# A change to a kernel

A Trainium2 kernel in raw Bass. Each change is traced through the code before it is run; then its result is given, and at the end why.

## The inputs

From the reference program:

~~~python
D_MODEL = 1024
BATCH = 1
SEQ = 512
DEPTH = 1
DEC_BATCH = 8
DEC_SEQ = 4
PAST_LEN = 1024
PAGE_SIZE = 128
A_HEADS = 8
A_DK = 128
A_DV = 128
A_CHUNK = 32
B_HEADS = 8
B_KV_HEADS = 2
B_HEAD_DIM = 128
B_GROUP = B_HEADS // B_KV_HEADS
IDX_HEADS = 4
IDX_DIM = 64
TOPK_MAX = 256
Q_BLOCK = 64
N_BUCKETS = 32
MAX_DISTANCE = 128
PEER_HEADS = 8
N_KEYS = 128
N_EXPERTS = N_KEYS * N_KEYS
PEER_DKEY = 256
PEER_HALF = PEER_DKEY // 2
PEER_TOPK = 16
PEER_BLOCK = 256
ALPHA = (2.0 * DEPTH) ** 0.25
BETA = (8.0 * DEPTH) ** -0.25
LN_EPS = 1e-5
RMS_EPS = 1e-6
IN_SIZES = (A_HEADS * A_DK, A_HEADS * A_DK, A_HEADS * A_DV, A_HEADS * A_DV,
            B_HEADS * B_HEAD_DIM, B_KV_HEADS * B_HEAD_DIM, B_KV_HEADS * B_HEAD_DIM,
            IDX_HEADS * IDX_DIM, IDX_DIM, IDX_HEADS, D_MODEL, D_MODEL)
IN_WIDTH = sum(IN_SIZES)
kernel_name = 'hybrid_hgrn2_dsa_peer_step'
F32 = jnp.float32
~~~

The reference program's inputs, by name, type and shape:

~~~text
x_prompt: float32 [1, 512, 1024]
x_sample: float32 [8, 4, 1024]
cache_k: float32 [1, 80, 128, 2, 128]
cache_v: float32 [1, 80, 128, 2, 128]
cache_kidx: float32 [1, 80, 128, 64]
state_hgrn: float32 [1, 8, 8, 128, 128]
page_table: int32 [8, 8]
c_prompt: float32 [1, 1024]
c_sample: float32 [8, 1024]
w_ada: float32 [1, 1024, 6144]
b_ada: float32 [1, 6144]
w_in: float32 [1, 1024, 8004]
lb_param: float32 [2, 1024]
a_gnorm: float32 [1, 128]
t5_table: float32 [32, 8]
w_out: float32 [1, 1024, 1024]
ln1_g: float32 [1, 1024]
ln1_b: float32 [1, 1024]
w_peer_q: float32 [1, 1024, 2048]
peer_sub_keys: float32 [1, 2, 128, 128]
peer_u: float32 [1, 16384, 1024]
peer_v: float32 [1, 16384, 1024]
ln2_g: float32 [1, 1024]
ln2_b: float32 [1, 1024]
~~~

## The kernel

This version passes the check below. Parts that the changes do not touch are left out, as marked.

~~~python
import math
from dataclasses import dataclass
from contextlib import ExitStack
import numpy as np
import concourse.bass as bass
from concourse import mybir
F32 = mybir.dt.float32
U32 = mybir.dt.uint32
I32 = mybir.dt.int32
ALU = mybir.AluOpType
ACT = mybir.ActivationFunctionType
AX = mybir.AxisListType
P = 128
D = 1024
KD = D // P
SEQ = 512
TILES = SEQ // P
NB, NS = 8, 4
ST = NB * NS
N = SEQ + ST
PAST, PAGE = 1024, 128
PAGES = PAST // PAGE
H = 8
# ... lines 24 to 32 left out
COLS = {"qa": 0, "fa": 1024, "ia": 2048, "ga": 3072, "qb": 4096, "kv": 5120, "ix": 5632, "gate_a": 5956, "gate_b": 6980}
WIN = 8004
SH1, SC1, G1, SH2, SC2, G2 = range(6)
PH, PK, TOPK = 8, 128, 16
GROUP = 2
# ... lines 38 to 41 left out
def dap(ap, offset, pattern):
    return bass.AP(ap.tensor, ap.offset + offset, pattern)
def constants():
# ... lines 45 to 50 left out
    c["ident"] = np.eye(P)
# ... lines 52 to 54 left out
    own = (s // NS == t // NS)
# ... lines 56 to 61 left out
    keep[SEQ::NS] = 0
    c["keep"] = np.tile(keep, (P, 1))
    c["ownseq"] = np.arange(ST)[:, None] // NS == np.arange(NB)[None]
# ... lines 65 to 67 left out
    key = np.concatenate([np.arange(PAST), PAST + np.arange(ST) % NS])
    oh = [(np.arange(32)[:, None] == bucket(PAST + i - key)[None]) for i in range(NS)]
    c["t5s"] = np.concatenate(oh, 0)
    row = np.arange(P)
    c["rowq"] = (row[:, None] // 32 == (row[None] // GQ) % NS)
    c["expand"] = (np.arange(ST)[:, None] == row[None] // GQ)
    c["fold"] = (row[:, None] % ST == np.arange(ST)[None])
    c["iota16"] = np.tile(np.arange(TOPK), (P, 1))
    c["iotap"] = row[:, None]
# ... lines 77 to 80 left out
    def step(self, ins, sem=None):
        sem = sem or self.chain
# ... lines 83 to 86 left out
def program(nc, a, o):
# ... lines 88 to 92 left out
    stores = {name: nc.alloc_semaphore(name) for name in ("p_out", "r_out0", "r_out1", "r_out2", "r_out3", "x_cst", "e_out")}
    stores.update({f"s_wb{i}": nc.alloc_semaphore(f"s_wb{i}") for i in range(3)})
    def sem(name):
        if name in stores:
            return stores[name]
        live.append(nc.alloc_semaphore(name))
        return live[-1]
# ... lines 100 to 110 left out
    PS = es.enter_context(nc.psum_tensor("PS", [P, 8 * 512], F32))
    def bank(i, w=512, p=P, off=0):
        return PS[0:p, 512 * i + off:512 * i + off + w]
    mod_d = nc.dram_tensor("mod_d", [1 + NB, 6 * D], F32, kind="Internal").ap()
# ... lines 115 to 122 left out
    ident = place("ident", [P, P])
# ... lines 124 to 169 left out
    def load_w_in(sp, n):
        name, off, w = chunks[n]
        src = dap(a["w_in"], COLS[name] + off, [[WIN, P], [P * WIN, KD], [1, w]])
        sp.dma_start(wb[:, n % WR, :, 0:w], src).then_inc(s_wb[n % WR], 16)
    s_c, s_x, s_id, s_ba = sem("s_c"), sem("s_x"), sem("s_id"), sem("s_ba")
    s_wa = [sem(f"s_wa{k}") for k in range(KD)]
    m_ct, m_ctready, m_ps, m_row, m_tr, m_xt, m_h, m_ha, m_chain, m_modT = (sem(f"m_{k}") for k in
        ("ct", "ctready", "ps", "row", "tr", "xt", "h", "ha", "chain", "modT"))
    groups = [slice(32 * j, 32 * j + 1 + NB) for j in range(4)]
    seq3 = lambda ap: ap.rearrange("p (b i) -> p b i", i=NS)
    with nc.Block() as block:
# ... lines 181 to 203 left out
        def _(pe):
            pe.wait_ge(s_id, 16)
            pe.wait_ge(s_c, 32)
            for k in range(KD):
                last = nc.tensor.transpose(bank(0, 9, P, 16 * k), c9[:, P * k:P * k + P], ident[0:9, 0:9])
# ... lines 209 to 221 left out
            def flips(k):
# ... lines 223 to 225 left out
                for t in range(TILES):
                    nc.tensor.transpose(bank(4 + k % 2, P, P, P * t), xt[:, t, P * k:P * k + P], ident[:, :])
                nc.tensor.transpose(bank(6 + k % 2, ST), xt[0:ST, TILES, P * k:P * k + P], ident[0:ST, 0:ST]).then_inc(m_xt, 1)
            flips(0)
            flips(1)
            for j in range(4):
                pe.wait_ge(m_row, j + 1)
                for i in range(4):
                    last = nc.tensor.transpose(bank((0, 2, 3, 1)[j], 9, P, 16 * i), modr[groups[j], 0, P * i:P * i + P], ident[groups[j], groups[j]])
# ... lines 235 to 238 left out
        def _(act):
            act.dma_start(ident[:, :], a["ident"]).then_inc(s_id, 16)
# ... lines 241 to 259 left out
        def _(dve):
# ... lines 261 to 267 left out
            c.step(nc.vector.tensor_tensor(lbp[:, :, :], lbp[:, :, :], lbm[:, 2, :].unsqueeze(1).to_broadcast([P, 2, H]), ALU.subtract), m_sm)
# ... lines 269 to 278 left out
            for j in range(4):
                src = bank((0, 2, 3, 1)[j], 64).rearrange("p (k c) -> p k c", c=16)[:, :, 0:9]
                c.step(nc.vector.tensor_copy(modT[:, 4 * j:4 * j + 4, :], src))
            c.step(nc.vector.tensor_scalar(modT[:, KD:2 * KD, :], modT[:, KD:2 * KD, :], 1.0, None, ALU.add), m_modT)
            by_seq = lambda j: modT[:, j, 1:9].unsqueeze(2).to_broadcast([P, NB, NS])
# ... lines 284 to 294 left out
    for n, (name, off, _) in enumerate(chunks):
# ... lines 296 to 301 left out
        elif name in ("qa", "fa"):
# ... lines 303 to 305 left out
    rows_of = [next(n for n, x in enumerate(chunks) if x[0] == "kv"), len(chunks) - 2, len(chunks) - 1]
# ... lines 307 to 312 left out
    unit_of = {(name, chunks[n][1] // 512, j): u for u, (n, name, j) in enumerate(units)}
    unit_of[("ix", 0, 0)] = next(u for u, x in enumerate(units) if x[1] == "ki")
# ... lines 315 to 318 left out
    with nc.Block() as block:
        @block.sync
        def _(sp):
# ... lines 322 to 326 left out
            for j, po in enumerate(("k_prompt", "v_prompt")):
# ... lines 328 to 335 left out
            for j, src, name in ((1, gb0, "gate_b"), (2, qb0, "qb"), (3, ga0, "gate_a")):
                if name == "gate_a":
                    sp.wait_ge(p_sgused, 2)
                else:
                    for half in range(2):
                        u = unit_of[(name, half, 0)]
                        sp.wait_ge(p_free[u % SLOTS], u // SLOTS + 1)
                sp.dma_start(dap(mix_d, j * P * H * N, [[2 * P, P], [P * 2 * P, H // 2], [1, 2 * P]]),
                             src[:, :, :].rearrange("p (a b) w -> p a (b w)", b=2)).then_inc(p_mix, 16)
            sp.wait_ge(p_modr, 8)
            for j in range(4):
                sp.dma_start(dap(mod_d, 512 * j, [[6 * D, 1 + NB], [2048, 3], [1, 512]]), modr[groups[j], :, :]).then_inc(p_modout, 16)
            sp.wait_ge(p_kvS, 1)
            for j, so in enumerate(("k_sample", "v_sample")):
# ... lines 350 to 363 left out
        def _(pe):
# ... lines 365 to 371 left out
            for u, (n, kind, j) in enumerate(units):
# ... lines 373 to 387 left out
                if kind == "kw":
                    pe.wait_ge(p_kiw, 1)
                    for t in range(TILES + 1):
                        m = P if t < TILES else ST
                        last = nc.tensor.transpose(bank(b0, ID + IH, m, KWCOL * t), kiw[:, P * t:P * t + m], ident[0:ID + IH, 0:ID + IH])
                    last.then_inc(p_unit, 1)
                    continue
                if kind == "sample":
                    for k in range(KD):
                        for g, c in enumerate(rows_of):
# ... lines 398 to 401 left out
                for k in range(KD):
# ... lines 403 to 406 left out
                    else:
                        m = ID + IH if kind == "ki" else P
                        lo = 256 if kind == "ki" else m * j
                        for half in range(2):
                            last = nc.tensor.matmul(bank(b0 + half, N // 2, m), w[:, lo:lo + m],
                                                    hT[:, k, N // 2 * half:N // 2 * (half + 1)], **fl)
                last.then_inc(p_unit, 1)
        def src(u, p=P, w=N):
# ... lines 415 to 420 left out
        def _(act):
            c = Counts(act, p_achain)
            for u, (n, kind, j) in enumerate(units):
                if kind not in ("qa", "ga", "fa", "gate_a", "gate_b"):
                    continue
                half = chunks[n][1] // 512
                h = 4 * half + j
                four = slice(4 * half, 4 * half + 4)
# ... lines 429 to 431 left out
                if kind == "qa":
                    nc.scalar.activation(tok2(q_s[:, h, :]), src(u), ACT.Silu).then_inc(free, 1)
                elif kind == "ga":
                    nc.scalar.activation(ga0[:, four, :], ps4, ACT.Silu).then_inc(free, 1)
                elif kind == "fa":
                    nc.scalar.activation(tok2(sn_s[:, h, :]), src(u), ACT.Sigmoid, scale=-1.0).then_inc(free, 1)
                elif kind == "gate_b":
                    nc.scalar.activation(gb0[:, four, :], ps4, ACT.Sigmoid).then_inc(free, 1)
                else:
                    nc.scalar.activation(sg[:, half, :, :], ps4, ACT.Sigmoid).then_inc(p_sg, 1)
                    act.wait_ge(p_sg, half + 1)
                    act.sem_inc(free, 1)
        @block.vector
        def _(dve):
            c = Counts(dve, p_chain)
            for u, (n, kind, j) in enumerate(units):
# ... lines 448 to 454 left out
                half = chunks[n][1] // 512
                free = p_free[u % SLOTS]
                if kind == "gate_a":
                    v = unit_of[("ga", half, 0)]
                    dve.wait_ge(p_free[v % SLOTS], v // SLOTS + 1)
                    dve.wait_ge(p_sg, half + 1)
                    four = ga0[:, 4 * half:4 * half + 4, :]
                    nc.vector.tensor_tensor(four, four, sg[:, half, :, :], ALU.mult).then_inc(p_sgused, 1)
                    continue
                dve.wait_ge(p_unit, u + 1)
                if kind == "qb":
                    nc.vector.tensor_scalar(qb0[:, 4 * half:4 * half + 4, :], bank(2 * (u % SLOTS)).rearrange("p (h t) -> p h t", t=P),
                                            float(P) ** -0.5, None, ALU.mult).then_inc(free, 1)
                elif kind == "qi":
                    nc.vector.tensor_copy(tok2(qi_s[:, j, :]), src(u)).then_inc(free, 1)
                elif kind == "ki":
                    c.step(nc.vector.tensor_copy(tok2(kiw[:, :]), src(u, ID + IH)), p_kiw)
                    nc.vector.tensor_copy(tok2(ki_s[0:ID, :]), src(u, ID)).then_inc(free, 1)
                elif kind == "ia":
                    nc.vector.tensor_copy(v_s[:, j, 512 * half:512 * half + 512], src(u, P, 512)).then_inc(free, 1)
                elif kind == "kv":
                    c.step(nc.vector.tensor_copy(kv_s[:, j, :], src(u, P, 512)), p_kvdone)
# ... lines 477 to 528 left out
    def recurrence(r, buf, banks, mg_out, head0, carried):
# ... lines 530 to 544 left out
        def keys_out(act, n):
            act.wait_ge(r["kdp"], n + 1)
            nc.scalar.activation(buf(n).kd[:, :, :], bank(banks(n)[0]).rearrange("p (i k) -> p i k", k=P), ACT.Copy).then_inc(r["kdt"], 1)
# ... lines 548 to 556 left out
        def decay(dve, c, n):
# ... lines 558 to 560 left out
            c.step(nc.vector.tensor_tensor(runs(b.ab), runs(b.bc)[:, :, CH - 1:CH].to_broadcast([P, NCH, CH]), runs(b.bc), ALU.subtract), r["d"])
        def scaled(dve, c, n):
            b, h = buf(n), head0(n)
            c.step(nc.vector.tensor_tensor(b.sn, b.sn, lbm[:, 1, h:h + 4].unsqueeze(2).to_broadcast([P, 4, P]), ALU.mult))
# ... lines 565 to 569 left out
        def masked(dve, c, n):
            shape = [P, 4, P // CH, CH]
            dve.wait_ge(r["kdp"], n + 1)
            c.step(nc.vector.tensor_tensor(buf(n).scm[:, :].rearrange("p (i c s) -> p i c s", c=P // CH, s=CH),
                                           bank(banks(n)[1], P).rearrange("p (i s) -> p i s", s=CH).unsqueeze(2).to_broadcast(shape),
                                           cmask[:, :].rearrange("p (c s) -> p c s", s=CH).unsqueeze(1).to_broadcast(shape), ALU.mult), r["scm"])
# ... lines 576 to 591 left out
        def scores(pe, n):
# ... lines 593 to 599 left out
            for i in range(4):
                last = nc.tensor.transpose(bank(A, P, P, P * i), b.ab[:, P * i:P * i + P], ident[:, :])
# ... lines 602 to 650 left out
    def first_buffers(g):
# ... lines 652 to 654 left out
        ab, bc, eb, ke = (one(name, i) for i, name in enumerate(("ab", "bc", "eb", "ke")))
# ... lines 656 to 668 left out
    by_seq = lambda ap: ap.rearrange("p (b t) -> p b t", t=NS)
# ... lines 670 to 675 left out
    with nc.Block() as block:
        @block.sync
        def _(sp):
# ... lines 679 to 698 left out
            for t in range(1, TILES):
                for j, src in enumerate((q_s, sn_s)):
                    sp.dma_start(dap(rec_d, (2 * (t - 1) + j) * P * H * P, [[H * P, P], [P, H], [1, P]]), src[:, :, P * t:P * t + P]).then_inc(r_spill, 16)
# ... lines 702 to 736 left out
        def _(pool):
            pool.wait_ge(r_own, 16)
            for h in range(H):
                if h >= 2:
                    pool.wait_ge(q_dss, 2 * (h - 1))
                nc.gpsimd.tensor_tensor(vm[:, h % 2, :, :], v_s[0:ST, TILES, P * h:P * h + P].unsqueeze(1).to_broadcast([ST, NB, P]),
                                        ownseq[:, :].unsqueeze(2).to_broadcast([ST, NB, P]), ALU.mult).then_inc(q_vm, 1)
        @block.scalar
        def _(act):
# ... lines 746 to 758 left out
            def queries(d):
# ... lines 760 to 765 left out
                nc.scalar.activation(main, bank(late_bank(d), 3 * P).rearrange("p (t w) -> p t w", w=P), ACT.Copy, scale=sc).then_inc(l_ev, 1)
                at = 6 * P + ST * i
                nc.scalar.activation(lstage[:, e % 3, at:at + ST], bank(late_bank(d), ST, P, 3 * P), ACT.Copy, scale=sc).then_inc(l_ev, 1)
# ... lines 769 to 774 left out
            nc.scalar.activation(kdS[:, :, :], PS[0:ST, 512 * 5:512 * 7].rearrange("p (h k) -> p h k", k=P), ACT.Copy).then_inc(q_kdt, 1)
# ... lines 776 to 789 left out
        def _(dve):
            c = Counts(dve, r_chain)
            dve.wait_ge(r_in, 32)
            c.step(nc.vector.tensor_copy(by_head(keepS[:, :]), keep[:, SEQ:N].unsqueeze(1).to_broadcast([P, H, ST])))
# ... lines 794 to 798 left out
            c.step(nc.vector.tensor_tensor(by_seq(abS[:, :]), by_seq(bcS[:, :])[:, :, NS - 1:NS].to_broadcast([P, H * NB, NS]), by_seq(bcS[:, :]),
                                           ALU.subtract), q_d)
            rec.scaled(dve, c, 1)
            c.step(nc.vector.tensor_tensor(snS, snS, lbm[:, 1, :].unsqueeze(2).to_broadcast([P, H, ST]), ALU.mult))
# ... lines 803 to 809 left out
            def sample(h):
# ... lines 811 to 814 left out
                last = by_seq(ebS[:, ST * h:ST * h + ST])[:, :, NS - 1:NS].to_broadcast([P, NB, P])
# ... lines 816 to 823 left out
            c.step(nc.vector.tensor_tensor(by_head(scmS[:, :]), by_head(bank(7, H * ST, ST, 256)), smask[:, :].unsqueeze(1).to_broadcast([ST, H, ST]), ALU.mult), q_scm)
# ... lines 825 to 834 left out
        def _(pe):
# ... lines 836 to 854 left out
            for h in range(H):
                last = nc.tensor.transpose(bank(5, P, ST, P * h), abS[:, ST * h:ST * h + ST], ident[:, :])
# ... lines 857 to 872 left out
            def sample_outputs(h):
                pe.wait_ge(r_s0[h % 4], 16 * (h // 4 + 1))
                nc.tensor.matmul(bank(7, ST, P, ST * h), v_s[0:ST, TILES, P * h:P * h + P], scmS[:, ST * h:ST * h + ST], start=True, stop=False)
                for b in range(NB):
                    last = nc.tensor.matmul(bank(7, NS, P, ST * h + NS * b), s0[:, h % 4, b, :], qS[:, h, NS * b:NS * b + NS],
# ... lines 878 to 907 left out
    JALL = TILES * PH * TOPK + JS
    NG = JALL // GROUP
    PT = PH * TOPK
    GT = PT // GROUP
    HT = GT // 2
    GS = P // ST
    DR = 8
    widths = [P * (t + 1) for t in range(TILES)]
    rowsof = lambda t: P if t < TILES else ST
    SPAN = lambda b0, lo, hi, p=P: PS[0:p, 512 * b0 + lo:512 * b0 + hi]
# ... lines 918 to 929 left out
    i16 = fresh("i16", [P, 2 * PH, TOPK], U32)
    w16 = fresh("w16", [P, 2 * PH, TOPK])
    vrows = fresh("vrows", [P, 512])
# ... lines 933 to 956 left out
    cand = cf("cand", [P, PH, TOPK * TOPK])
    oneh = sb("oneh", [P, PT, TOPK], F32, where["cf"])
    vec2 = sb("vec2", [P, 3, D], F32, where["cf"])
    i16f = cf("i16f", [P, 2 * PH, TOPK])
# ... lines 961 to 965 left out
    zs = cf("zs", [P, 2, PH])
# ... lines 967 to 1054 left out
    u_vec, u_x, u_yr, u_var, u_std, u_xn, u_one, u_h2, u_tr, u_h2T, u_qc, u_s, u_sc, u_top, u_xst, u_hst, u_pch = (sem(f"u_{k}") for k in
# ... lines 1056 to 1058 left out
    e_sp, e_ir = sem("e_sp"), sem("e_ir")
    e_dot, e_act, e_wts, e_dg, e_vdone, e_ff, e_var, e_std, e_fin, e_out, e_ids, e_g, e_ex, e_gn, e_egs, e_fl = (sem(f"e_{k}") for k in
        ("dot", "act", "wts", "dg", "vdone", "ff", "var", "std", "fin", "out", "ids", "g", "ex", "gn", "egs", "fl"))
    s_in, s_w, s_pad0, s_pad, s_qp, s_new, s_ixm, s_relS, s_relw, s_fold, s_foldr, s_sels, s_sl, s_max, s_exp, s_norm, s_tr, s_spT, s_merge = (
        sem(f"s_{k}") for k in ("in", "w", "pad0", "pad", "qp", "new", "ixm", "relS", "relw", "fold", "foldr", "sels", "sl", "max",
                                "exp", "norm", "tr", "spT", "merge"))
    s_kx = [sem(f"s_kx{i}") for i in range(NB)]
    s_kv = [sem(f"s_kv{i}") for i in range(3)]
    s_kvu, s_t5 = sem("s_kvu"), sem("s_t5")
    kv_slot = lambda n: kv2 if n % 3 == 2 else kvr[:, n % 3, :, :]
    key_slot = lambda b: kxa[:, b, :, :] if b < NB // 2 else kxb[:, b - NB // 2, :, :]
    z_ga, t_ga, b_ht, b_ev, b_mul = (sem(f"{k}") for k in ("z_ga", "t_ga", "b_ht", "b_ev", "b_mul"))
    b_sp = [sem(f"b_sp{i}") for i in range(3)]
# ... lines 1072 to 1077 stand in the diff
    E0 = D0 // 2
    spilled = [e for e in range(E0, PAIRS) if not is_raw(e)]
    nth_spill = {e: sum(1 for x in spilled if x % 3 == e % 3 and x <= e) for e in spilled}
    nth_mul = {e: (e - PAIRS // 2) // 2 + 1 for e in range(PAIRS // 2, PAIRS)}
    def late_chunk(d):
        e = d // 2
        if e < PAIRS // 2:
            return d
        return 16 + 8 * (e % 2) + 2 * ((e - PAIRS // 2) // 2) + d % 2
# ... lines 1087 to 1094 left out
    def put(first, per, *steps):
        for i, s in enumerate(steps):
            beats[first + int(i / per)].append(s)
# ... lines 1098 to 1103 left out
    def tile_steps(t):
        idx = [("idx", t, h) for h in range(IH)] if t else []
        tops = [("top", t, r) for r in range(KSEL_P // 8)] if t else []
        return idx, tops + [("sel", t, 0)], [("y", t, c) for c in range(KD)], [("query", t, n) for n in range(2 * PH + 2)]
# ... lines 1108 to 1111 left out
    for n, st_ in enumerate(q0):
# ... lines 1113 to 1120 left out
    put(-1, 1e9, *s0_, *att(0), *y0, *norms(0), ("flip", 0, 0), ("h2r", 0, 0), ("h2r", 1, 0), *mixed_in, ("rec", 0, 0), *tail0,
        ("spread", 0, 0), ("spread", 0, 1), ("rec", 1, 0))
    put(0, 0.8, *lates)
    REC_AT = ((-1, 0), (-1, 1), (34, 36), (45, 50), (73, 83), (92, 97))
    for t, b in ((1, 10), (2, 52), (3, 106)):
        ix, tp, ys, qs = tile_steps(t)
        for n in (2 * t - 2, 2 * t - 1):
            if t > 1:
                put(REC_AT[n][0], 1, ("rec", n, 0))
            put(REC_AT[n][1], 1, *[("rec", n, k) for k in range(1, 10)])
        put(b, 2, *ix)
        b1 = b + 2
        put(b1, 2 if t == 1 else 2, *tp)
        b2 = b1 + 9
        put(b2, 1 if t == 1 else 0.75, *att(t))
        b3 = b2 + (7 if t == 1 else 9)
        put(b3, 1.5 if t == 1 else 1, *ys)
        b4 = b3 + (6 if t == 1 else 8)
        put(b4, 1, *norms(t))
        b5 = b4 + (4 if t == 1 else 5)
        put(b5, 1, ("flip", t, 0))
        put(b5 + 1, 1.5 if t == 1 else 1, *qs)
        b6 = b5 + (13 if t == 1 else 19)
        put(b6, 2 if t == 1 else 1, *picks(t))
        b7 = b6 + (5 if t == 1 else 9)
        put(b7, 1, ("spread", t, 0), ("spread", t, 1))
        put(max(b5 + 2, GT * t - HT + 1), 1, ("h2r", 2 * t, 0))
        put(32 * (2 * t) + 2, 1, ("h2r", 2 * t + 1, 0))
    S = 162
    put(S, 1, ("sset", 0, 0))
    put(S + 8, 1, *[("six", b, 0) for b in range(NB)])
    put(S + 16, 1, ("sset", 1, 0), ("smid", 0, 0), ("smid", 1, 0), ("smid", 2, 0))
    put(S + 20, 1.5, *[("stop", r, 0) for r in range(KSEL_S // 8)])
    put(S + 26, 0.5, *[("sk", b, 0) for b in range(NB)])
    put(S + 43, 1, ("smask", 0, 0), ("smax", 0, 0), ("snorm", 0, 0), ("sflip", 0, 0))
    put(S + 48, 0.7, *[("sv", b, 0) for b in range(NB)])
    put(S + 61, 1, ("smerge", 0, 0))
    put(S + 62, 2, *[("y", TILES, c) for c in range(KD)])
    put(S + 66, 1, *norms(TILES))
    put(S + 70, 1, ("flip", TILES, 0))
    put(S + 71, 2, *[("query", TILES, n) for n in range(2 * PH + 2)])
    put(S + 80, 1, ("ssearch", 0, 0))
# ... lines 1163 to 1169 stand in the diff
                if kind in ("y", "late") or kind == "query" and k < 2 * PH]
    early_w = [s for s in beats[-1][:beats[-1].index(("rec", 0, 0))] if s[0] in ("y", "late") or s[0] == "query" and s[2] < 2 * PH]
    use_at, slot_at, nth_at, before = {}, {}, {}, {}
    held, uses, nxt = [None] * WRING, [0] * WRING, 0
    for n, piece in enumerate(pieces_w):
        if piece[0] == "y" and piece[2] == 0 or n == len(early_w):
            nxt = 0
        use_at[piece], slot_at[piece], before[piece] = n, nxt, held[nxt]
        uses[nxt] += 1
# ... lines 1179 to 1185 left out
    with nc.Block() as block:
        @block.sync
        def _(sp):
            for dst, name in ((causal, "causal"), (fold2, "fold"), (iota16, "iota16")):
                sp.dma_start(dst[:, :], a[name]).then_inc(z_in, 16)
            sp.dma_start(skT[:, :, :], a["sub_keys_t"]).then_inc(z_in, 16)
            for i in range(6):
                lo = (1 + NB) * i
                sp.dma_start(vrows[lo:lo + 1 + NB, :], dap(mod_d, G1 * D + 512 * i, [[6 * D, 1 + NB], [1, 512]])).then_inc(z_v, 16)
# ... lines 1195 to 1200 stand in the diff
                sp.dma_start(dst.rearrange("p (a b) w -> p a (b w)", b=2),
                             dap(mix_d, j * P * H * N + t * P * H * P, [[2 * w, P], [P * 2 * w, H // 2], [1, 2 * w]])).then_inc(s, 16)
            def tile_loads(t):
                w = widths[t]
                sp.dma_start(bt[:, :, SEQ - w:SEQ], dap(t5x_d, P - 1 + SEQ - w, [[H * 640 - 1, P], [640, H], [1, w]])).then_inc(z_bt, 16)
                mixed(qbt[:, :, :], 2, t, z_q)
                if t == 0:
                    mixed(mgt[:, :, :], 0, t, z_ga)
                mixed(gbt[:, :, :], 3, t, z_ga)
            def chunk(piece):
# ... lines 1211 to 1214 left out
                if kind == "late":
                    src = dap(a["w_late"], late_chunk(k) * P * KD * P, [[KD * P, P], [P, KD], [1, P]])
                else:
                    src = dap(a["w_oq"], (k if kind == "y" else KD + k) * P * KD * P, [[KD * P, P], [P, KD], [1, P]])
                sp.dma_start(wr[i][:, :, :], src).then_inc(w_in[i], 16)
# ... lines 1220 to 1234 left out
            def vectors(t):
                r = rowsof(t)
                src = dap(a["x_prompt"], P * t * D, [[D, P], [1, D]]) if t < TILES else dap(a["x_sample"], 0, [[D, ST], [1, D]])
                if t >= 2:
                    sp.wait_ge(e_out, 16 * (t - 1))
                sp.dma_start(x1p[0:r, t % 2, :], src).then_inc(u_x, 16)
            def rows_out(t):
                r = rowsof(t)
# ... lines 1243 to 1277 left out
            def key_pages(b):
                for g in range(PAGES):
                    src = a["cache_ix"][bass.ds(page(b, g), 1)].rearrange("o d p -> (o d) p")
                    half = g // (PAGES // 2)
                    sp.dma_start(key_slot(b)[ID * half:ID * half + ID, g % (PAGES // 2), :], src).then_inc(s_kx[b], 16)
            def pages(n):
                for g in range(PAGES):
                    if n < NB:
                        src = a["cache_kt"][bass.ds(page(n, g), 1)].rearrange("o d g p -> (o d) (g p)")
                    else:
                        src = a["cache_v"][0, bass.ds(page(n - NB, g), 1)].rearrange("o p g d -> (o p) (g d)")
                    sp.dma_start(kv_slot(n)[:, g, :], src).then_inc(s_kv[n % 3], 16)
# ... lines 1290 to 1294 left out
            for i in range(NS):
# ... lines 1296 to 1322 left out
            sp.wait_ge(e_out, 16 * (TILES + 1))
        @block.gpsimd
        def _(pool):
            c = Counts(pool, u_pch)
            table = dap(a["peer_uv"], 0, [[2 * D, PK * PK], [1, 2 * D]])
            def gathers(q):
                for j in jobs_of(q):
                    t, m, g = place_of(j)
                    if j % PT == 0 and t < TILES:
                        pool.wait_ge(e_ir, t + 1)
# ... lines 1333 to 1356 left out
        def _(pe):
            def values(q):
                for half in range(2):
                    for j in jobs_of(q):
                        t, m, g = place_of(j)
                        last_m = (PT // GS if t < TILES else JS) - 1
                        if half == 0:
# ... lines 1364 to 1367 left out
                        at = 512 * (6 + half)
                        row = ST * ((g + 2 * half) % GS)
                        mm = nc.tensor.matmul(PS[row:row + ST, at:at + 512], dg[:, j % DR, :],
                                              uv[j % RING][:, D + 512 * half:D + 512 * half + 512], start=m == 0, stop=m == last_m)
                        if half == 1:
# ... lines 1373 to 1375 left out
                if h == 0:
                    pe.wait_ge(z_q, 16 * (t + 1))
                    if t == 0:
                        pe.wait_ge(z_knc, 2)
                    else:
                        pe.wait_ge(t_rel, IH * t)
                if n >= 2:
                    pe.wait_ge(t_add, n - 1)
                nc.tensor.matmul(bank(n % 2, widths[t]), qbt[:, h, :], kTp[:, h // GQ, 0:widths[t]], start=True, stop=True).then_inc(t_lg, 1)
# ... lines 1385 to 1390 stand in the diff
                    last = nc.tensor.transpose(bank(2 + n % 2, P, P, P * s), pw[:, n % 4, P * s:P * s + P], ident[:, :])
                last.then_inc(t_tr, 1)
            def weighted(n):
                t, h = n // H, n % H
                pe.wait_ge(t_pT, n + 1)
                if h % GQ == 0 and n >= 2 * GQ:
                    pe.wait_ge(t_merge, n // GQ - 1)
                for s in range(t + 1):
                    last = nc.tensor.matmul(bank(4 + (n // GQ) % 2, P, P, P * (h % GQ)), kv_s[:, s, 256 + P * (h // GQ):256 + P * (h // GQ) + P],
# ... lines 1400 to 1423 left out
            def project(t, c):
                r = rowsof(t)
# ... lines 1426 to 1430 left out
                for k in range(KD):
                    lhs = mgt[:, k, :] if t < TILES else mgS[:, k, :]
                    last = nc.tensor.matmul(SPAN(0, P * c, P * c + P, r), lhs, w[:, k, :], start=k == 0, stop=k == KD - 1)
                last.then_inc(w_use, 1)
            def spread_row(t, j, b0):
                r = rowsof(t)
                for half in range(2):
                    if j >= 3:
                        row = 6 * (1 + NB) + 2 * (j - 3) + half
                        lhs = ident[0:VR, row:row + 1].to_broadcast([VR, r])
                    elif t < TILES:
                        row = (1 + NB) * (2 * j + half)
                        lhs = ident[0:VR, row:row + 1].to_broadcast([VR, P])
                    else:
                        pe.wait_ge(u_sel, 1)
# ... lines 1446 to 1455 stand in the diff
                    pe.wait_ge(u_yr, t + 1)
                    spread_row(t, 2, 0)
                    spread_row(t, 4, 2)
                elif k == 3:
                    pe.wait_ge(u_gd, t + 1)
                    spread_row(t, 1, 4)
            def flip_rows(t):
                r = rowsof(t)
                pe.wait_ge(u_h2, t + 1)
                for k in range(KD):
                    last = nc.tensor.transpose(SPAN(4, P * k, P * k + r), h2[0:r, P * k:P * k + P], ident[0:r, 0:r])
                last.then_inc(u_tr, 1)
            def query(t, n):
                r = rowsof(t)
                if n < 2 * PH:
                    if n == 0:
                        pe.wait_ge(u_h2T, t + 1)
                    if n >= 2:
                        pe.wait_ge(u_qc, 2 * PH * t + n - 1)
# ... lines 1475 to 1481 left out
                if 0 <= m < 2 * PH:
                    pe.wait_ge(u_qc, 2 * PH * t + m + 1)
                    if t < TILES:
                        if m >= 2:
                            pe.wait_ge(u_sc, 2 * PH * t + m - 1)
                        nc.tensor.matmul(bank(2 + m % 2, PK), qT[:, m % 2, :], skT[:, m % 2, :], start=True, stop=True).then_inc(u_s, 1)
                    else:
                        g, slot = (m // 2) // 2, 2 * ((m // 2) % 2) + m % 2
                        nc.tensor.matmul(PS[ST * g:ST * g + ST, 512 * 2 + PK * slot:512 * 2 + PK * slot + PK], qT[:, m % 2, 0:ST],
                                         skT[:, m % 2, :], start=True, stop=True).then_inc(u_s, 1)
            def index_keys(b):
# ... lines 1493 to 1498 stand in the diff
                    lo = ID * half
                    last = nc.tensor.matmul(bank(half), qipad[lo:lo + ID, b, :, :], key_slot(b)[lo:lo + ID, :, :], start=b == 0, stop=b == NB - 1)
                last.then_inc(s_ixm, 1)
            cols = lambda g, lo, hi: SPAN(0, lo, hi) if g == 0 else SPAN(3, lo, hi) if lo < PAST else SPAN(2, 480, 512)
            def sample_keys(b):
                if b == 0:
                    pe.wait_ge(s_foldr, 1)
                    pe.wait_ge(s_t5, 16)
                    for g in range(2):
# ... lines 1508 to 1511 left out
                for g in range(2):
                    for i, (lo, hi) in enumerate(pieces[0:2]):
# ... lines 1514 to 1527 left out
            def step(kind, t, k):
# ... lines 1529 to 1540 left out
                elif kind == "rec" and k == 4:
                    tile = rec_tile(t)
                    if tile == 1:
                        pe.wait_ge(u_qc, 2 * PH)
                        pe.wait_ge(e_ir, 1)
# ... lines 1546 to 1559 left out
                elif kind == "late":
                    late(k)
                elif kind == "y":
                    project(t, k)
                elif kind == "norm":
                    norm_rows(t, k)
                elif kind == "spread" and k == 0:
                    pe.wait_ge(e_gn, t + 1)
                    for g in range(GS):
                        for s in range(GS):
# ... lines 1570 to 1575 stand in the diff
                    query(t, k)
                elif kind == "six":
                    index_keys(t)
                elif kind == "smid" and t == 1:
                    pe.wait_ge(s_relw, 1)
                    for lo, hi in pieces:
                        last = nc.tensor.matmul(SPAN(3, lo, hi, ST), fold2[:, :], rels[:, lo:hi], start=True, stop=True)
                    last.then_inc(s_fold, 1)
                elif kind == "sk":
                    sample_keys(t)
# ... lines 1586 to 1591 left out
                elif kind == "sflip":
                    for g in range(2):
                        pe.wait_ge(s_norm, g + 1)
                        past, new = (0, PAST) if g == 0 else (ST, 0)
                        for s in range(PAGES):
                            nc.tensor.transpose(SPAN(3 * g, P * s, P * s + P), ps_s[:, g, past + P * s:past + P * s + P], ident[:, :])
                        nc.tensor.transpose(bank(2 + 3 * g, P, ST), ps_s[:, g, new:new + ST], ident[:, :]).then_inc(s_tr, 1)
                elif kind == "sv":
                    sample_values(t)
            for g in range(2):
                for t in range(TILES):
                    nc.tensor.transpose(bank(2 + 2 * g, P, P, P * t), kv_s[:, t, P * g:P * g + P], ident[:, :])
                last = nc.tensor.transpose(bank(3 + 2 * g, ST), kv_s[0:ST, TILES, P * g:P * g + P], ident[0:ST, 0:ST])
# ... lines 1605 to 1611 left out
        def _(act):
            def activations(q):
                t = q // GT
                if q == 0:
                    act.wait_ge(z_in, 16 * 5)
                if q % GT == 0 and t < TILES:
                    act.wait_ge(e_ir, t + 1)
                elif q % GT == 0:
                    act.wait_ge(e_gn, TILES + 1)
# ... lines 1621 to 1623 left out
                for j in jobs_of(q):
# ... lines 1625 to 1627 left out
                    nc.scalar.activation(wts[:, q % 2, j % GROUP:j % GROUP + 1], acts[:, q % 2, j % GROUP:j % GROUP + 1],
                                         ACT.Copy, scale=w).then_inc(e_wts, 1)
                for j in jobs_of(q):
# ... lines 1631 to 1633 left out
                    nc.scalar.activation(dg[:, j % DR, :], fold2[:, :], ACT.Copy, scale=wts[:, q % 2, j % GROUP:j % GROUP + 1]).then_inc(e_dg, 1)
# ... lines 1635 to 1641 left out
            def flipped(n):
# ... lines 1643 to 1646 left out
                nc.scalar.activation(pT[:, n % 2, 0:widths[t]], bank(2 + n % 2, widths[t]), ACT.Copy).then_inc(t_pT, 1)
            def query(t, n):
                r = rowsof(t)
                if n < 2 * PH:
                    act.wait_ge(w_use, use_at[("query", t, n)] + 1)
                    if n >= 2:
                        act.wait_ge(u_s, 2 * PH * t + n - 1)
                    nc.scalar.activation(qT[:, n % 2, 0:r], bank(n % 2, r), ACT.Copy).then_inc(u_qc, 1)
                m = n - 1
                if 0 <= m < 2 * PH and t < TILES:
                    act.wait_ge(u_s, 2 * PH * t + m + 1)
                    if m >= 2:
                        act.wait_ge(u_top, 2 * PH * t + m - 1)
                    nc.scalar.activation(s_r[:, m % 2, :], bank(2 + m % 2, PK), ACT.Copy).then_inc(u_sc, 1)
                if n == 2 * PH and t == TILES:
                    act.wait_ge(u_s, 2 * PH * (t + 1))
                    nc.scalar.activation(s_smp[:, :, :], bank(2).rearrange("p (s k) -> p s k", k=PK), ACT.Copy).then_inc(u_sc, 1)
            def late(d):
# ... lines 1665 to 1673 left out
                fn, sc = (ACT.Copy, float(P) ** -0.5) if e < 4 else (ACT.Silu if is_silu(e) else ACT.Sigmoid, 1.0)
# ... lines 1675 to 1678 left out
            def recur(n, k):
                t, g, b = rec_tile(n), n % 2, rec_buf(n)
                if k == 0:
# ... lines 1682 to 1688 left out
                    elif n == 1:
                        act.wait_ge(e_gn, 1)
# ... lines 1691 to 1694 left out
                    for j, dst in enumerate((b.q, b.sn)):
# ... lines 1696 to 1714 left out
            def step(kind, t, k):
# ... lines 1716 to 1736 left out
                elif kind == "norm" and k == 1:
                    r = rowsof(t)
                    act.wait_ge(u_var, t + 1)
                    nc.scalar.activation(mv[0:r, 3:4], mv[0:r, 2:3], ACT.Sqrt).then_inc(u_std, 1)
                elif kind == "flip":
                    r = rowsof(t)
                    act.wait_ge(u_tr, t + 1)
                    nc.scalar.activation(h2T[:, :, 0:r], SPAN(4, 0, D).rearrange("p (k t) -> p k t", t=P)[:, :, 0:r], ACT.Copy).then_inc(u_h2T, 1)
# ... lines 1745 to 1749 left out
                    nc.scalar.activation(cols, cols, ACT.Exp).then_inc(e_ex, 1)
                elif kind == "h2r":
                    tt, hf = t // 2, t % 2
                    act.wait_ge(u_hst, 16 * (tt + 1))
                    if t >= 2:
                        act.wait_ge(e_dot, GROUP * HT * (t - 1))
                    for s in range(GS):
                        if tt < TILES:
                            act.dma_start(h2r[ST * s:ST * s + ST, t % 2, :, :],
# ... lines 1759 to 1775 stand in the diff
                    nc.scalar.activation(mv2[0:r, 3:4], mv2[0:r, 2:3], ACT.Sqrt).then_inc(e_std, 1)
                elif kind == "fin" and k == 4:
                    act.wait_ge(e_fin, t + 1)
                    dst = dap(o["y_prompt"], P * t * D, [[D, P], [1, D]]) if t < TILES else dap(o["y_sample"], 0, [[D, ST], [1, D]])
                    act.dma_start(dst, x1p[0:rowsof(t), t % 2, :]).then_inc(e_out, 16)
                elif kind == "smid" and t == 0:
                    act.wait_ge(s_ixm, NB)
                    nc.scalar.activation(rels[:, :], SPAN(0, 0, TW), ACT.Relu, scale=ID ** -0.5).then_inc(s_relS, 1)
                elif kind == "smax":
# ... lines 1785 to 1788 left out
                elif kind == "sflip":
                    for g in range(2):
                        act.wait_ge(s_tr, g + 1)
                        nc.scalar.activation(pTs[:, g, 0:PAGES, :], SPAN(3 * g, 0, PAST).rearrange("p (s r) -> p s r", r=P), ACT.Copy)
                        nc.scalar.activation(pTs[0:ST, g, PAGES, :], bank(2 + 3 * g, P, ST), ACT.Copy).then_inc(s_spT, 1)
# ... lines 1794 to 1799 left out
        def _(dve):
# ... lines 1801 to 1851 left out
            def norm(t, k):
                r = rowsof(t)
                x, y = x1p[0:r, t % 2, :], SPAN(0, 0, D, r)
                if k == 0:
# ... lines 1856 to 1858 left out
                    c.step(nc.vector.tensor_copy(h2[0:r, :], SPAN(2, 0, D, r)))
# ... lines 1860 to 1867 left out
                elif k == 2:
# ... lines 1869 to 1871 left out
                    c.step(nc.vector.tensor_tensor(x, x, SPAN(4, 0, D, r), ALU.mult), u_gd)
                else:
                    dve.wait_ge(u_bc, 5 * t + 4)
                    c.step(nc.vector.tensor_tensor(x, x, SPAN(2, 0, D, r), ALU.add), u_xn)
                    c.step(nc.vector.scalar_tensor_tensor(h2[0:r, :], SPAN(0, 0, D, r), 1.0, x, ALU.add, ALU.mult))
                    dve.wait_ge(u_bc, 5 * t + 5)
                    c.step(nc.vector.tensor_tensor(h2[0:r, :], h2[0:r, :], SPAN(4, 0, D, r), ALU.add), u_h2)
            def top16(vals, idx, src):
                c.step(nc.vector.max(vals[:, 0:8], src))
                c.step(nc.vector.max_index(idx[:, 0:8], vals[:, 0:8], src))
                c.step(nc.vector.match_replace(pk[:, :], vals[:, 0:8], src, MARK))
                c.step(nc.vector.max(vals[:, 8:16], pk[:, :]))
                c.step(nc.vector.max_index(idx[:, 8:16], vals[:, 8:16], pk[:, :]), u_top)
            def best_pairs(t, h):
# ... lines 1886 to 1888 left out
                c.step(nc.vector.tensor_tensor(cand[:, h, :].rearrange("p (a b) -> p a b", b=TOPK),
                                               val[:, 0, :].unsqueeze(2).to_broadcast(shape), val[:, 1, :].unsqueeze(1).to_broadcast(shape), ALU.add))
# ... lines 1891 to 1896 left out
            def choose(t, k):
                nh = PH if t < TILES else 2
# ... lines 1899 to 1905 left out
                elif k <= 6:
# ... lines 1907 to 1910 left out
                    if k % 3 == 1:
                        c.step(nc.vector.tensor_tensor(one, posf[:, j, 0:ne].unsqueeze(2).to_broadcast([P, ne, TOPK]),
                                                       iota16[:, :].unsqueeze(1).to_broadcast([P, ne, TOPK]), ALU.is_equal))
                    elif k % 3 == 2:
                        c.step(nc.vector.tensor_tensor(one4, one4, idf.unsqueeze(2).to_broadcast([P, nh, TOPK, TOPK]), ALU.mult))
                    else:
                        c.step(nc.vector.tensor_reduce(pick[:, j, 0:ne], one, AX.X, ALU.add))
                elif k == 7:
# ... lines 1919 to 1921 left out
                    c.step(nc.vector.scalar_tensor_tensor(ids, pick[:, 0, 0:ne], float(PK), pick[:, 1, 0:ne], ALU.mult, ALU.add), e_ids)
                    c.step(nc.vector.tensor_tensor(g3, top3, top3[:, :, 0:1].to_broadcast([P, nh, TOPK]), ALU.subtract), e_g)
                else:
                    dve.wait_ge(e_ex, t + 1)
                    c.step(nc.vector.tensor_reduce(zs[:, 0, 0:nh], g3, AX.X, ALU.add))
                    c.step(nc.vector.reciprocal(zs[:, 1, 0:nh], zs[:, 0, 0:nh]))
                    c.step(nc.vector.tensor_tensor(g3, g3, zs[:, 1, 0:nh].unsqueeze(2).to_broadcast([P, nh, TOPK]), ALU.mult), e_gn)
            def finish(t, k):
                r = rowsof(t)
# ... lines 1931 to 1937 stand in the diff
                    n = min(r, P // 2)
                    parts = [(0, r, 0)] + [(lo, lo + n, 1) for lo in range(0, r, n)]
                    for i, (lo, hi, half) in enumerate(parts):
                        at = (lo + P // 2 * half) % P
                        cols = slice(512 * half, 512 * half + 512)
                        ff = PS[at:at + hi - lo, 512 * (6 + half):512 * (7 + half)]
                        xs = x1p[lo:hi, t % 2, cols]
                        if t == TILES:
                            c.step(nc.vector.tensor_tensor(ff, ff, vec2[lo:hi, 2, cols], ALU.mult))
# ... lines 1947 to 1953 left out
                elif k == 2:
                    dve.wait_ge(e_std, t + 1)
                    c.step(nc.vector.tensor_scalar(x, x, mv2[0:r, 0:1], mv2[0:r, 3:4], ALU.subtract, ALU.mult))
                    c.step(nc.vector.tensor_tensor(x, x, vec2[0:r, 0, :], ALU.mult))
                elif k == 3:
                    c.step(nc.vector.tensor_tensor(x, x, vec2[0:r, 1, :], ALU.add), e_fin)
            def sample_setup(k):
                if k == 0:
                    dve.wait_ge(s_pad0, 1)
                    for b in range(NB):
                        for e in range(2):
                            c.step(nc.vector.tensor_copy(qipad[0:ID, b, e:IH:2, NS * b:NS * b + NS],
                                                         qi_s[ID * e:ID * e + ID, :, SEQ + NS * b:SEQ + NS * b + NS]))
# ... lines 1967 to 1969 left out
                dve.wait_ge(s_in, 16 * (1 + NS + 3 + 3))
                c.step(nc.vector.tensor_tensor(mgS[:, :, :], mgS[:, :, :], gaS[:, :, :], ALU.mult))
                qv = lambda g, b0, b1: qbS[:, GQ * g:GQ * g + GQ, NS * b0:NS * b1].rearrange("p r t -> p t r")
                for g in range(2):
# ... lines 1974 to 1976 left out
                    c.step(nc.vector.tensor_tensor(tbias[:, g, :].rearrange("p (t r) -> p t r", r=GQ), rowq[:, :].rearrange("p (t r) -> p t r", r=GQ),
                                                   tab[:, GQ * g:GQ * g + GQ].unsqueeze(1).to_broadcast([P, ST, GQ]), ALU.mult))
            def step(kind, t, k):
# ... lines 1980 to 2020 left out
                elif kind == "y" and t == TILES and k == KD - 1:
                    rows = ident[0:VR, 0:6 * (1 + NB)].rearrange("p (j c) -> p j c", c=1 + NB)[:, :, 1:1 + NB]
                    c.step(nc.vector.tensor_copy(seqsel[0:VR, 0:6 * ST].rearrange("p (j b i) -> p j b i", b=NB, i=NS),
                                                 rows.unsqueeze(3).to_broadcast([VR, 6, NB, NS])), u_sel)
                elif kind == "norm":
                    norm(t, k)
                elif kind == "query" and t < TILES and k >= 2:
                    m = k - 2
                    dve.wait_ge(u_sc, 2 * PH * t + m + 1)
# ... lines 2030 to 2032 left out
                elif kind == "ssearch":
                    dve.wait_ge(u_sc, 2 * PH * TILES + 1)
# ... lines 2035 to 2040 left out
                elif kind == "spread" and k == 0:
# ... lines 2042 to 2046 left out
                    c.step(nc.vector.tensor_copy(gater[:, t % 2, :].rearrange("p (g m) -> p g m", m=ST), both[:, :, 1, :]), e_ir)
# ... lines 2048 to 2055 left out
                elif kind == "smid" and t == 2:
                    dve.wait_ge(s_fold, 1)
                    c.step(nc.vector.tensor_scalar(sels[:, :], SPAN(3, 0, TW, ST), IH ** -0.5, None, ALU.mult), s_foldr)
# ... lines 2059 to 2081 left out
            for g in range(2):
                c.step(nc.vector.tensor_copy(kTp[:, g, :], SPAN(2 + 2 * g, 0, N)), z_knc)
            for q in range(-1, NG + 1):
                if q >= GT and q % GT == 0:
                    finish(q // GT - 1, 0)
# ... lines 2087 to 2091 left out
_INS = ["x_prompt", "x_sample", "cache_kt", "cache_v", "cache_ix", "state_hgrn", "page_table", "c_prompt", "c_sample",
        "w_ada", "b_ada", "w_in", "lb_param", "a_gnorm", "t5_table", "w_oq", "w_late", "ln1_g", "ln1_b", "sub_keys_t",
        "peer_uv", "ln2_g", "ln2_b"]
_OUTS = {"y_prompt": (1, SEQ, D), "y_sample": (NB, NS, D), "k_prompt": (1, 1, SEQ, 2, P), "v_prompt": (1, 1, SEQ, 2, P),
         "kidx_prompt": (1, 1, SEQ, ID), "s_prompt": (1, 1, H, P, P), "k_sample": (1, NB, NS, 2, P),
         "v_sample": (1, NB, NS, 2, P), "kidx_sample": (1, NB, NS, ID), "s_sample": (1, NB, H, P, P)}
# ... lines 2098 to 2119 left out
~~~

## The check

Each version is built for the chip and then run in the instruction-level simulator with its race detector on. The run must end, and the outputs must be finite and agree with the reference within bounds. A version can fail by a data race, a semaphore race, a deadlock, NaN or inf, wrong values, a read of memory that it has not written, or a refusal by the build. The simulator fills memory that was never written with NaN and refuses most reads of bytes that still belong to an earlier tile. The race detector takes semaphore waits and drains, with what follows from them, as order. Queue order serves between TensorE's matmuls and transposes, except in the row-tile case below; on another engine it does not order a compute instruction's write after an earlier compute instruction's read, whatever the distance. It also counts as data races, when nothing orders them, two engines on one PSUM bank and 32-partition quadrant, reads included; two matmuls from different row tiles of one tiling mode into one bank and quadrant; and two Pool instructions in which different Q7 cores both read or both write the same 16 partitions, the cores being counted from each operand's start partition. A wait on an engine's compute instruction covers its earlier compute instructions. Most reads of SBUF or PSUM bytes last written under another tensor's name are refused, padding included.

## Change 1, to the kernel above

~~~diff
--- before.py
+++ after.py
@@ -1072,6 +1072,8 @@
     z_v, u_bc, u_gd, u_sel = (sem(k) for k in ("z_v", "u_bc", "u_gd", "u_sel"))
     seqsel = qT[:, :, :].rearrange("p a b -> p (a b)")
     VR = 6 * (1 + NB) + 4
+    VF = VR + 6
+    e_fv, e_fs = sem("e_fv"), sem("e_fs")
     PAIRS = LATE // 2
     is_raw = lambda e: e >= PAIRS // 2 and e % 2 == 1
     is_silu = lambda e: e >= PAIRS // 2 and e % 2 == 0
@@ -1163,7 +1165,7 @@
     put(S + 81, 2, *picks(TILES))
     put(S + 75, 1, ("h2r", 2 * TILES, 0))
     for t in range(TILES):
-        put(GT * (t + 1) - 3, 1, ("fload", t, 0))
+        put((58, 114, 168, 249)[t], 1, *[("fload", t, j) for j in range(3)])
         put(GT * (t + 1), 1, *[("fin", t, k) for k in range(5)])
     put(NG, 1e9, ("fload", TILES, 0), *[("fin", TILES, k) for k in range(5)])
     pieces_w = [(kind, t, k) for q in range(-1, NG + 1) for kind, t, k in beats[q]
@@ -1195,6 +1197,9 @@
             for i, name in enumerate(("ln1_g", "ln1_b")):
                 lo = 6 * (1 + NB) + 2 * i
                 sp.dma_start(vrows[lo:lo + 2, :], dap(a[name], 0, [[512, 2], [1, 512]])).then_inc(z_v, 16)
+            for i, src in enumerate((dap(a["ln2_g"], 0, [[512, 2], [1, 512]]), dap(a["ln2_b"], 0, [[512, 2], [1, 512]]),
+                                     dap(mod_d, G2 * D, [[512, 2], [1, 512]]))):
+                sp.dma_start(vrows[VR + 2 * i:VR + 2 * i + 2, :], src).then_inc(z_v, 16)
             sp.dma_start(ptab[:, :], dap(a["page_table"], 0, [[0, P], [1, NB * PAGES]])).then_inc(z_in, 16)
             def mixed(dst, j, t, s):
                 w = rowsof(t)
@@ -1385,6 +1390,8 @@
             def flip(n):
                 t = n // H
                 pe.wait_ge(t_norm, n + 1)
+                if n % H == 0 and t >= 2:
+                    pe.wait_ge(e_fv, 3 * (t - 1))
                 if n >= 2:
                     pe.wait_ge(t_pT, n - 1)
                 for s in range(t + 1):
@@ -1446,10 +1453,21 @@
                         lhs = seqsel[0:VR, ST * (2 * j + half):ST * (2 * j + half) + ST]
                     last = nc.tensor.matmul(SPAN(b0, 512 * half, 512 * half + 512, r), lhs, vrows[0:VR, :], start=True, stop=True)
                 last.then_inc(u_bc, 1)
+            def last_norm_row(t, j):
+                if j == 0 and t < TILES - 1:
+                    pe.wait_ge(e_ir, t + 2)
+                elif j == 0:
+                    pe.wait_ge(u_sc, 2 * PH * TILES + 1)
+                else:
+                    pe.wait_ge(e_fv, 3 * t + j)
+                for half in range(2):
+                    row = VR + 2 * j + half
+                    last = nc.tensor.matmul(bank(2 + half), ident[0:VF, row:row + 1].to_broadcast([VF, P]), vrows[0:VF, :], start=True, stop=True)
+                last.then_inc(e_fl, 1)
             def norm_rows(t, k):
                 if k == 0:
                     if t == 0:
-                        pe.wait_ge(z_v, 16 * 8)
+                        pe.wait_ge(z_v, 16 * 11)
                     spread_row(t, 0, 2)
                     spread_row(t, 3, 4)
                 elif k == 1:
@@ -1493,6 +1511,7 @@
                 if b == 0:
                     pe.wait_ge(s_pad, 2)
                     pe.wait_ge(s_qp, 16)
+                    pe.wait_ge(e_fv, 3 * (TILES - 1))
                     nc.tensor.matmul(bank(2, ST), qiall[:, :], ki_s[0:ID, SEQ:N], start=True, stop=True)
                 pe.wait_ge(s_kx[b], 128)
                 for half in range(2):
@@ -1570,6 +1589,8 @@
                             last = nc.tensor.matmul(PS[ST * s:ST * s + ST, 1024 + 2 * ST * g:1024 + 2 * ST * g + 2 * ST],
                                                     ident[:, ST * g:ST * g + ST], eg[:, :, ST * s:ST * s + ST], start=True, stop=True)
                     last.then_inc(e_sp, 1)
+                elif kind == "fload" and t < TILES:
+                    last_norm_row(t, k)
                 elif kind == "flip":
                     flip_rows(t)
                 elif kind == "query":
@@ -1759,17 +1780,17 @@
                                           dap(h2_d, (P * tt + 2 * ST * hf) * D, [[D, ST], [ST * D, 2], [1, D]])).then_inc(e_hr[t % 2], 16)
                         else:
                             act.dma_start(h2r[ST * s:ST * s + ST, t % 2, 0, :], dap(h2_d, SEQ * D, [[D, ST], [1, D]])).then_inc(e_hr[t % 2], 16)
+                elif kind == "fload" and t < TILES:
+                    if k == 0:
+                        act.wait_ge(e_gn, t + 2)
+                        if t >= 1:
+                            act.wait_ge(e_fin, t)
+                    act.wait_ge(e_fl, 3 * t + k + 1)
+                    nc.scalar.activation(vec2[:, k, :], SPAN(2, 0, D), ACT.Copy).then_inc(e_fv, 1)
                 elif kind == "fload":
-                    r = rowsof(t)
-                    act.wait_ge(e_gn, min(t + 2, TILES + 1))
-                    if t >= 1:
-                        act.wait_ge(e_out, 16 * t)
-                    if t < TILES:
-                        for j, v in enumerate((dap(a["ln2_g"], 0, [[0, P], [1, D]]), dap(a["ln2_b"], 0, [[0, P], [1, D]]), dap(mod_d, G2 * D, [[0, P], [1, D]]))):
-                            act.dma_start(vec2[:, j, :], v).then_inc(e_fl, 16)
-                    else:
-                        for b in range(NB):
-                            act.dma_start(vec2[NS * b:NS * b + NS, 2, :], dap(mod_d, (1 + b) * 6 * D + G2 * D, [[0, NS], [1, D]])).then_inc(e_fl, 16)
+                    act.wait_ge(e_fin, t)
+                    for b in range(NB):
+                        act.dma_start(vec2[NS * b:NS * b + NS, 2, :], dap(mod_d, (1 + b) * 6 * D + G2 * D, [[0, NS], [1, D]])).then_inc(e_fs, 16)
                 elif kind == "fin" and k == 1:
                     r = rowsof(t)
                     act.wait_ge(e_var, t + 1)
@@ -1931,7 +1952,9 @@
                 x = x1p[0:r, t % 2, :]
                 if k == 0:
                     dve.wait_ge(e_vdone, min(PT * (t + 1), JALL))
-                    dve.wait_ge(e_fl, 48 * (t + 1) if t < TILES else 48 * TILES + 16 * NB)
+                    dve.wait_ge(e_fv, 3 * min(t + 1, TILES))
+                    if t == TILES:
+                        dve.wait_ge(e_fs, 16 * NB)
                     if t < TILES:
                         ff = SPAN(6, 0, D)
                         c.step(nc.vector.tensor_tensor(ff, ff, vec2[:, 2, :], ALU.mult))
~~~

### Trace

Step 1. Hunks in order.
- Sems: `VF = VR + 6`; new semaphores `e_fv`, `e_fs`.
- Schedule: `fload` of tile t becomes three steps from beats 58, 114, 168, 249.
- sync: three more loads into `vrows` rows VR.., on `z_v`.
- PE `flip`: a wait on `e_fv`.
- PE `last_norm_row`: two matmuls into banks 2 and 3, `e_fl`; the `z_v` wait goes from 16*8 to 16*11.
- PE `index_keys`: at b == 0, a wait on `e_fv` of `3 * (TILES - 1)`.
- PE `step`: dispatch of `fload`.
- ACT: `fload` copies banks 2-3 into `vec2[:, k, :]` with `e_fv`; the sample tile still uses DMA, now on `e_fs`.
- DVE `finish`: waits `e_fv`, and `e_fs` for the sample tile.

Step 2. Rows of `vrows`. VR = 6*9 + 4 = 58, VF = 64. Six loads fill rows 0-53, two fill 54-57, three fill 58-63. `ident[0:VF, row:row+1]` picks row 58 + 2j + half, at most 63. Every row contracted is written, so no NaN enters from an unwritten row. The DMA count is 6 + 2 + 3 = 11, which is `16 * 11`. `norm_rows(0, 0)` waits for all of it before any `fload` on PE if tile 0's norm stands earlier, and it does: `norms(0)` is in beat -1.

Step 3. Shape and operand legality. Each matmul has K = 64, M = 128, N = 512 fp32, which is one bank: the Trainium skill's page on PSUM gives 512 fp32 columns as the limit. ScalarE reads PSUM and writes SBUF with a [P, 1024] copy. Legal.

Step 4. Values. `vec2` slot 0 gets ln2_g, slot 1 ln2_b, slot 2 the G2 row 0 of `mod_d`, the same sources as the removed DMAs. `[[512, 2], [1, 512]]` splits 1024 into two halves, and `bank(2 + half)` puts them back in order. For the sample tile slot 2 rows 0-31 are overwritten by DMA after `act.wait_ge(e_fin, t)` with t = 4, so after tile 3's finish. Its slots 0 and 1 stay as tile 3 left them. Closed.

Step 5. Waits removed. The old ACT `fload` waited `e_out` 16*t; the new one waits `e_fin` t. `vec2` is read by `finish` only through DVE, and the `e_fin` step is `finish`'s last use of `vec2`, so `e_fin` covers it. The reuse of `x1p` has its own wait on `e_out` in `vectors`. `e_gn` t + 2 still protects the `cand`/`oneh` bytes that share the region. No loss here.

Step 6. Does `last_norm_row` wait for banks 2-3 to be free? GT = 128/2 = 64. Tile 1: b = 10, b7 = 10+2+9+7+6+4+13+5 = 56, so `("spread", 1, 0)` is in beat 56. `fload` 0 is in beats 58, 59, 60 and waits `e_ir` 2, which DVE's spread(1, 0) step raises after reading bank 2. For tile 2: b7 = 52+2+9+9+8+5+19+9+1 must be formed exactly: b1 = 54, b2 = 63, b3 = 72, b4 = 80, b5 = 85, b6 = 104, b7 = 113. `fload` 1 is in 114-116, after that spread, waiting `e_ir` 3.

Step 7. Tile 3: b1 = 108, b2 = 117, b3 = 126, b4 = 134, b5 = 139, b6 = 158, b7 = 167. `fload` 2 is `put(168, 1, ...)`, so its steps stand in beats 168 (j = 0), 169 (j = 1), 170 (j = 2). `e_ir` 4 comes from the spread in beat 167. Good for j = 0.

Step 8. `flip` waits. Tile 2's attention starts at beat 63 and waits `e_fv` 3; `fload` 0 ends at beat 60. Tile 3's starts at 117 and waits `e_fv` 6; `fload` 1 ends at 116. On the PE queue each producer stands ahead of its waiter. Closed by `put(b2, ...)`.

Step 9. Does the same hold for `index_keys`? S = 162, and `put(S + 8, 1, *[("six", b, 0) ...])` places ("six", 0, 0) in beat 170, the beat of ("fload", 2, 2). `put` does `beats[first + int(i / per)].append(s)`, so order inside a beat is the order of the `put` calls. The `six` call stands above the `for t in range(TILES):` loop that puts `fload`. Beat 170 therefore holds ("six", 0, 0) before ("fload", 2, 2).

Step 10. Run beat 170 on PE. `e_fv` after `fload` 0 and 1 is 6; (2, 0) and (2, 1) bring it to 8. PE meets `index_keys(0)` and `pe.wait_ge(e_fv, 3 * (TILES - 1))`, that is 9. The ninth increment is ACT's copy for (2, 2), which first does `act.wait_ge(e_fl, 3 * t + k + 1)` = 9. `e_fl` 9 is raised by `last_norm_row(2, 2)`, which is behind the blocked wait on the same PE queue. `e_fv` has no other writer: the sample DMAs go to `e_fs`. PE waits on ACT, ACT waits on PE.

Step 11. Could anything reorder beat 170? The PE loop over the beats is left out, as are a few lines near `put`. The printed uses, `beats[-1].index(("rec", 0, 0))` and `for kind, t, k in beats[q]`, take list order as issue order. No printed line sorts a beat, so the cycle stands.

Step 12. The remaining place: `fload` 3 in beats 249-251 waits `u_sc` 2*8*4 + 1 = 65, raised by ACT in the sample query at the end of beats 233-241. That is earlier on both queues. `finish(TILES, 0)` waits `e_fv` 12 and `e_fs` 128, both reachable but for the cycle.

Step 13. Weighing. The recurrence's banks are left out, so a bank 2-3 conflict beside `fload` can be neither shown nor excluded. The cycle at beat 170 needs no particular timing: `e_fv` cannot pass 8 while PE stands at the wait for 9. The forecast is a hang, met on every schedule unless an unseen line reorders the beat.

Verdict before the run: it deadlocks (chance of passing: 6 in 100).

### Result

The version deadlocked.

~~~text
DeadlockException: Deadlock detected!
simulate(): machine quiescent with 29 timeline(s) still parked — deadlock:
  Core 0: PE waits for ACT, ACT waits for PE.
  Core 0: PE is stuck at I-11386 (Matmult, kernel.py:1515): e_fv (Sem243) is 8 and must be >= 9. ACT I-15559 (Activation, kernel.py:1789) would add 1, but ACT is stuck at it; 3 more instructions would add to it.
  Core 0: ACT is stuck at I-15559
~~~

## Trying a fix

Steps 9 and 10 found this. PE stands at `index_keys(0)`'s new wait with `e_fv` at 8 of 9; ACT's parked `activation` for ("fload", 2, 2) is the ninth increment, and the "3 more" are `fload` 3's. The third step must come before beat 170, with `fload` 2 still after its spread.

~~~diff
--- before.py
+++ after.py
@@ -1166,5 +1166,5 @@
     put(S + 75, 1, ("h2r", 2 * TILES, 0))
     for t in range(TILES):
-        put((58, 114, 168, 249)[t], 1, *[("fload", t, j) for j in range(3)])
+        put((58, 114, 168, 249)[t], 2 if t == 2 else 1, *[("fload", t, j) for j in range(3)])
         put(GT * (t + 1), 1, *[("fin", t, k) for k in range(5)])
     put(NG, 1e9, ("fload", TILES, 0), *[("fin", TILES, k) for k in range(5)])
~~~

With two steps a beat, int(i / 2) gives beats 168, 168 and 169, so `e_fv` can reach 9 before `six` begins in beat 170. The spreads of beats 167 and 168 stay ahead. PE now waits for ACT inside beat 168, as the sample queries at two a beat already do. No count or space changes. A bank conflict with the recurrence or a buffer clash near `fload`, hidden so far, is the remaining risk; passing is more likely than not. Chance of passing: 74 in 100.

The patched version passed the check.

The run confirms that the cycle is gone and that no fault behind it shows; the patched version was not run on a chip. The patch cures the fault, adds no wait and gives up only tile 2's one-step-a-beat spacing. "must come before beat 170" is too strict: a place in beat 170 ahead of ("six", 0, 0) also satisfies the list order, as putting `fload` before `six` would give.

## Why change 1 failed

An engine stopped at a wait issues nothing behind it, so a wait must stand after every step of its own queue that its count needs. That comes from the code and the message. Before the change `fload` was DMA work on ACT and `index_keys` had no such wait. A chip would hang too: the Trainium skill's page on debugging hangs lists unsatisfiable semaphore waits as a usual cause (not run).

The trace in hindsight. The forecast was right, and by the true cause. Steps 9 and 10 decided it, and both hold. Recounted, the beats of steps 6 to 8 (56, 113, 167, then 63 and 117), the 11 loads, `u_sc` 65 and `e_fs` 128 hold. One slip stands in step 6: its sum for tile 2's b7 ends in a stray `+1` and adds to 114, while the chain it then forms gives the right 113, so nothing rests on it. Step 11 rested on the left-out PE loop taking each beat in list order; the deadlock at 8 against 9 bears that out. Step 6 rested partly on left-out DVE lines for the read of bank 2, and step 13 left a conflict on banks 2 and 3 open; the pass of the patched version settles both for that version in the simulator.

To carry over. When a change adds or moves a wait whose count needs, directly or through another engine, work that the same engine must first issue, list the beat of the last producing step and of the waiting step. The producing step must stand first; where they share a beat, check the order of the `put` calls.
